# A change to a kernel

A Trainium2 kernel in raw Bass. Each change is traced through the code before it is run; then its result is given, and at the end why.

## The inputs

From the reference program:

~~~python
D_MODEL = 1024
BATCH = 1
SEQ = 512
DEPTH = 1
PLE_DIM = 256
M_HEADS = 4
M_HEAD_DIM = 128
M_WIDTH = M_HEADS * M_HEAD_DIM
M_CONV = 4
M_CHUNK = 64
DA_HEADS = 4
DA_HEAD_DIM = 64
DA_V_DIM = 2 * DA_HEAD_DIM
DA_QK_WIDTH = DA_HEADS * 2 * DA_HEAD_DIM
DA_WIDTH = DA_HEADS * DA_V_DIM
Q_BLOCK = 128
REL_BUCKETS = 32
REL_MAX_DIST = 128
D_FF = 2816
FFN_CONV = 3
N_BRANCHES = 2
EPS = 1e-6
NEG_BIG = -1e30
SPLITS = (M_WIDTH, M_WIDTH, M_WIDTH, M_WIDTH, M_HEADS, M_HEADS,
          DA_QK_WIDTH, DA_QK_WIDTH, DA_WIDTH, N_BRANCHES * D_MODEL)
IN_COLS = sum(SPLITS)
_first_inputs = first_inputs
DEPTH_2 = 2
N_MIXERS = 3
BLOCK = 128
NORM_EPS = 1e-6
SB_HEADS = 16
SB_HEAD_DIM = 64
SB_WIDTH = SB_HEADS * SB_HEAD_DIM
MLA_HEADS = 8
MLA_NOPE_DIM = 128
MLA_ROPE_DIM = 64
MLA_QK_DIM = MLA_NOPE_DIM + MLA_ROPE_DIM
MLA_V_DIM = 128
MLA_Q_RANK = 256
MLA_KV_RANK = 128
MLA_WIDTH = MLA_HEADS * MLA_V_DIM
ROPE_THETA = 10000.0
SWA_HEADS = 16
SWA_KV_HEADS = 4
SWA_HEAD_DIM = 64
H_A = 8
def setup_inputs(seed=0):
    out = dict(first_inputs(seed))
    for name, value in second_inputs(seed + 1).items():
        if name != "x":
            out[name + "_2"] = value
    for name, value in third_inputs(seed + 2).items():
        if name != "x":
            out[name + "_3"] = value
    return out
def setup_inputs(seed=0):
    import zlib
    import numpy as np
    out = dict(_drawn_inputs(seed))
    spreads = {}
    factors = {'m_conv_b': 7.518,
     'norm_ple_g': 8.0,
     'l0_norm_2': 8.0,
     'l1_norm_2': 8.0,
     'l1_q_a_norm_2': 8.0,
     'l1_kv_a_norm_2': 8.0,
     'l1_q_head_norm_2': 8.0,
     'l1_k_head_norm_2': 8.0,
     'norm_post_g_3': 23.424,
     'b_ada_3': 8.0,
     'norm_pre_g_3': 8.0,
     'sgu_ln_g_3': 6.527,
     'sgu_ln_b_3': 6.444,
     'sgu_b_3': 6.519,
     'fox_b_f_3': 3.939,
     'gnorm_a_g_3': 5.737,
     'gnorm_b_g_3': 5.94}
    for name, (base, spread) in spreads.items():
        noise = np.random.default_rng([zlib.crc32(name.encode()), seed]).standard_normal(out[name].shape)
        drawn = base * np.exp(spread * noise) if base else spread * noise
        out[name] = __import__('jax').numpy.asarray(drawn.astype(out[name].dtype))
    for name, factor in factors.items():
        out[name] = (out[name] * factor).astype(out[name].dtype)
    return out
~~~

## The kernel

This version passes the check below. Parts that the changes do not touch are left out, as marked.

~~~python
from contextlib import ExitStack
import numpy as np
import concourse.bass as bass
from concourse import mybir
F32 = mybir.dt.float32
F32R = mybir.dt.float32r
ALU = mybir.AluOpType
ACT = mybir.ActivationFunctionType
AX = mybir.AxisListType
P = 128
S = 512
D = 1024
DT = D // P
NQ = S // P
# ... lines 15 to 24 left out
MLA_HEADS, MLA_ROPE = 8, 64
MLA_QK = 128 + MLA_ROPE
Q_RANK, KV_RANK = 256, 128
FOX_HEADS, FOX_D = 8, 64
# ... lines 29 to 36 left out
PCOLS = dict(
# ... lines 38 to 40 left out
    eps=1, eps2=1, eps_da=1, rel=4)
# ... lines 42 to 61 left out
G_FF = G_FFN2 + 3 * CH
G_U, G_VG, G_FV, G_FQK, G_OUT4 = (G_FF + 1, G_FF + 4), G_FF + 2, G_FF + 5, G_FF + 7, G_FF + 11
FOX_TILES = FOX_HEADS * NQ
# ... lines 65 to 72 left out
G_FFN3 = G_OUT4 + 4
NPANEL = G_FFN3 + 3 * CH
ARENA_N = 17472
def build(nc, x_in, p_in, par_in, con_in, hot_in, rows_in, sguw_in, w_in, ada_in, rel_tmp, out, stage):
    with ExitStack() as ctx:
# ... lines 78 to 80 left out
        def sem(name):
            if name not in sems:
                sems[name] = ctx.enter_context(nc.semaphore(name))
            return sems[name]
# ... lines 85 to 87 left out
        YH = sb("YH", [P, DT, S], F32R)
        YL = sb("YL", [P, DT, S], F32R)
# ... lines 90 to 98 left out
        COLS = sb("COLS", [P, 64])
        SHIFT = sb("SHIFT", [P, 48], F32R)
        ARENA = sb("ARENA", [P, ARENA_N])
        PS = ctx.enter_context(nc.psum_tensor("PS", [P, 8, S], F32))
        PSF = PS[:, :, :].rearrange("p b n -> p (b n)")
        def par(name, i=0, rows=slice(0, P)):
            return PAR[rows, bass.ds(POFF[name] + i, 1)]
        def con(name):
            return CON[:, COFF[name]:COFF[name] + CCOLS[name]]
        IDENT, ONES, CAUSAL, NEGM = (con(n) for n in ("ident", "ones", "causal", "neg"))
# ... lines 109 to 122 left out
            def tiles(self, k, n=S):
                return self(k * n).rearrange("p (k n) -> p k n", k=k)
# ... lines 125 to 166 left out
        RAW = QKT0 = a.tiles(4)
        QKT = [QKT0, a.tiles(4)]
        RK, KBASE = a(S), a(S)
        PB, PT = a.tiles(2), a.tiles(2)
        RQ = PB[:, 0, :]
        a = Carve()
        GSQ = ARENA[:, 0:8 * S].rearrange("p (k n) -> p k n", k=8)
        UG, VGT, FV = a.tiles(4), a.tiles(NQ, 512), a.tiles(NQ, 512)
        LNB, SGW, SGB = a.tiles(2), a(1024).rearrange("p (h i) -> p h i", h=8), a(512).rearrange("p (q i) -> p q i", q=4)
        YA, YB = a.tiles(4), a.tiles(4)
        FQ, FK = a.tiles(2), a.tiles(2)
# ... lines 178 to 183 stand in the diff
            return PS[rows, b, :]
        @block.sync
        def _(sp):
            sp.dma_start(PAR[:, :], par_in).then_inc(sem("par_dma"), 16)
            sp.dma_start(WT[0][:, 0:PANEL // 2], w_in[0][:, 0:PANEL // 2]).then_inc(sem("w_dma0"), 16)
            for q in range(4):
                sp.dma_start(X[:, 2 * q:2 * q + 2, :], x_in[:, 2 * q:2 * q + 2, :]).then_inc(sem(f"x_dma{q}"), 16)
            sp.dma_start(CON[:, :], con_in).then_inc(sem("con_dma"), 16)
            sp.dma_start(WT[1][:, :], w_in[1]).then_inc(sem("w_dma1"), 16)
            def panel(g, s):
                sp.wait_ge(sem("w_lo"), g - 1)
# ... lines 195 to 241 left out
        def _(pe):
            n = dict(sq=0, acc=0, h=0, pending=False)
            tiles = [0]
            def open_panel(g):
                pe.wait_ge(sem("w_lo"), g + 1)
                return g
            def take():
                t = tiles[0]
                tiles[0] += 1
                b = t % 2
                if t >= 2:
                    pe.wait_ge(sem(f"a_free{b}"), t // 2)
                return b
            def exact3(o, w, r, first, last):
                i0 = nc.tensor.matmul(o, w[0], r[0], start=first, stop=False, skip_group_check=True)
                nc.tensor.matmul(o, w[0], r[1], start=False, stop=False, skip_group_check=True)
                i2 = nc.tensor.matmul(o, w[1], r[0], start=False, stop=last, skip_group_check=True)
# ... lines 259 to 265 left out
            def feature_tiles(g, s, kt, ncol, rh, rl, cols, base=0, first_of_panel=True, bank=None, done="a_done"):
# ... lines 267 to 275 left out
            def token_tiles(g, s, kt, ncol, width, nt):
                per = S // width
                for t0 in range(0, NQ, per):
                    for c in range(0, ncol, width):
# ... lines 280 to 288 left out
                        i2.then_inc(sem("a_done"), 1)
            h_hi, h_lo = (lambda k: HH[:, k, :]), (lambda k: HL[:, k, :])
            y_hi, y_lo = (lambda k: YH[:, k, :]), (lambda k: YL[:, k, :])
            def square(k):
                pe.wait_ge(sem("sq_ready"), n["sq"] + k + 1)
                i = nc.tensor.matmul(psb(3), ONES, SQP[:, k, :], start=k == 0, stop=k == DT - 1, skip_group_check=True)
# ... lines 295 to 297 left out
            def post_sum(bank, meanwhile):
# ... lines 299 to 302 left out
                for k in range(POST_ACC, DT):
# ... lines 304 to 306 left out
                    for t in range(NQ):
                        m = nc.tensor.matmul(PS[:, bank + t, 0:1], part[:, P * t:P * (t + 1)], ONES[:, 0:1], start=k == POST_ACC,
                                             stop=k == DT - 1, skip_group_check=True)
# ... lines 310 to 313 left out
            def shift_sums(g, c, m, o, opens=False):
                pe.wait_ge(sem("shift_ready"), 1)
                for k in range(DT):
                    w, v = wtile(g % 2, DT, 256, k, c, c + P) if g != G_FF else wtile(g % 2, DT, P, k, c, c + P), \
                        SHIFT[:, 16 * m + 2 * k:16 * m + 2 * k + 2]
                    i0 = nc.tensor.matmul(PS[:, o, 0:2], w[0], v, start=k == 0, stop=False, skip_group_check=True)
                    nc.tensor.matmul(PS[:, o, 0:2], w[1], v, start=False, stop=k == DT - 1, skip_group_check=True)
# ... lines 321 to 334 left out
            def raw_tile(g, c, b, src=(HH, HL), ncol=256, opens=False, sums=None, last=False, shift=None, warm=0):
# ... lines 336 to 339 left out
                for k in range(DT):
                    h_tile(k)
                    w = wtile(s, DT, ncol, k, c, c + P)
                    i0 = nc.tensor.matmul(psb(b), w[0], src[0][:, k, :], start=k == 0, stop=False, skip_group_check=True)
                    i1 = nc.tensor.matmul(psb(b), w[0], src[1][:, k, :], start=False, stop=False, skip_group_check=True)
                    i2 = nc.tensor.matmul(psb(b), w[1], src[0][:, k, :], start=False, stop=k == DT - 1, skip_group_check=True)
# ... lines 346 to 349 left out
                    if sums == "tiles":
# ... lines 351 to 353 left out
                i2.then_inc(sem("a_done"), 1)
# ... lines 355 to 370 left out
            def out_gemm(g0, src, ready):
                for g in range(g0, g0 + 4):
                    open_panel(g)
                    for c in (0, P):
# ... lines 375 to 381 left out
                        i2.then_inc(sem("a_done"), 1)
# ... lines 383 to 385 left out
            def out_step(g, src, ready, c, b, k):
                pe.wait_ge(sem(ready), k + 1)
                i0, i2 = exact3(psb(b), wtile(g % 2, 8, 256, k, c, c + P), (src[0][:, k, :], src[1][:, k, :]), k == 0, k == DT - 1)
                if c == 0 and k == 0:
                    used(g, i0)
                if k == DT - 1:
                    i2.then_inc(sem("a_done"), 1)
# ... lines 393 to 438 left out
            def vd_tile(q, half):
# ... lines 440 to 450 left out
                i2.then_inc(sem("a_done"), 1)
# ... lines 452 to 477 left out
            def da_panel(v):
# ... lines 479 to 482 left out
                for step in range(DA_STEPS[i], DA_STEPS[i + 1]):
# ... lines 484 to 491 left out
                    if k == DT - 1:
                        i2.then_inc(sem("a_done"), 1)
            def da_score(v):
# ... lines 495 to 499 left out
                for c in range(2):
                    r = slice(64 * c, 64 * c + 64)
                    m = nc.tensor.matmul(PS[:, b + c, 0:w], QB_[r, h % 2, P * j:w], KB_[r, h % 2, 0:w], start=True, stop=False,
                                         skip_group_check=True)
                pe.wait_ge(sem("dbias_ready"), h + 1)
                o = 512 * (h % 2) + 384 - P * j
                for c in range(2):
                    for part in (LBH, LBL):
                        m = nc.tensor.matmul(PS[:, b + c, 0:w], FLIP_R, part[:, o:o + w], start=False, stop=part is LBL,
                                             skip_group_check=True)
# ... lines 510 to 520 left out
            def da_squares(h):
                b = take()
                pe.wait_ge(sem("dsq_ready"), h + 1)
                nc.tensor.matmul(psb(b), ONES, SQB_, start=True, stop=True).then_inc(sem("a_done"), 1)
# ... lines 525 to 559 left out
            def ffn(g0, sums="one", shift=None, raws=2, src=(HH, HL)):
                t0 = tiles[0]
                def up(c, par_g):
                    raw = isinstance(c, int) and c == 0
                    for q in range(4):
# ... lines 565 to 570 left out
                        if not (isinstance(t, int) and t < 2):
                            pe.wait_ge(sem(f"a_free{b}"), (t0 + q) // 2 + 2 * c)
                        if raw and q < raws:
                            raw_tile(g, P * (q % 2), b, src, opens=q % 2 == 0 and (q > 0 or sums != "tiles"), sums=None if q else sums,
                                     last=src[0] is HH and q == raws - 1,
                                     shift=None if shift is None or (sums == "tiles" and not q) else (shift, SHIFT_BANKS[shift][q]),
                                     warm=WARM if sums == "tiles" and not q else 0)
# ... lines 578 to 585 left out
                        i2.then_inc(sem("a_done"), 1)
# ... lines 587 to 628 left out
            for p in range(SB_PAIRS):
                pe.wait_ge(sem("sqk_ready"), 2 * (p + 1))
                for i in (1, 3, 2, 0):
                    if p and i == 0:
                        pe.wait_ge(sem("so_read"), p)
                    for e in range(2):
                        b0, r = 2 + 3 * e, slice(64 * e, 64 * e + 64)
                        z = PSF[:, S * b0 + ZOFF[i]:S * b0 + ZOFF[i] + BLK[i]]
                        nc.tensor.matmul(z, SK_[r, p % 2, P * i:P * (i + 1)], SQ_[r, p % 2, P * i:S], start=i != 3, stop=False,
                                         skip_group_check=True)
# ... lines 639 to 649 left out
                else:
                    open_panel(G_OUT2)
                    ob = take(), take()
# ... lines 653 to 668 left out
                if p < SB_PAIRS - 1:
                    for k in range(5, 8):
                        i0, i2 = exact3(psb(bk), wtile(g % 2, 8, 256, k, P, 2 * P), (h_hi(k), h_lo(k)), False, k == 7)
                    i2.then_inc(sem("a_done"), 1)
                pe.wait_ge(sem("sa_ready"), 2 * p + 2)
                for i in range(NQ):
                    for e in range(2):
                        w = 2 * p + e
                        m = nc.tensor.matmul(PS[64 * e:64 * e + 64, 2, P * i:S], SV[:, i, 64 * w:64 * w + 64],
                                             AZ[e][:, ZOFF[i]:ZOFF[i] + BLK[i]], start=i == 0, stop=i == NQ - 1, skip_group_check=True)
                m.then_inc(sem("so_ready"), 1)
            for e in range(2):
                out_step(G_OUT2, (YH, YL), "sy_ready", P * e, ob[e], DT - 1)
            for g in range(G_OUT2 + 1, G_OUT2 + 4):
                open_panel(g)
# ... lines 684 to 689 left out
            for k0, k1 in ((0, 2), (2, 3)):
# ... lines 691 to 693 left out
                m.then_inc(sem("a_done"), 1)
            for g in range(G_MLG + 1, G_MLG + 4):
                raw_panel(g)
            def mla_v(t0, t1):
                s = G_MLV % 2
                for t in range(t0, t1):
                    for c in range(2):
                        b = take()
                        i0, i2 = exact3(psb(b), (YH[:, LAT + 2, P * t:P * (t + 1)], YL[:, LAT + 2, P * t:P * (t + 1)]),
# ... lines 703 to 705 left out
                        i2.then_inc(sem("a_done"), 1)
            def mla_proj(h, rope):
                g = mlh(h)
                ql = (lambda k: YH[:, LAT + k, :]), (lambda k: YL[:, LAT + k, :])
                kl = (lambda k: YH[:, LAT + 2, :]), (lambda k: YL[:, LAT + 2, :])
                if rope:
                    feature_tiles(g, g % 2, 2, 256, *ql, (P,), first_of_panel=False)
                else:
                    open_panel(g)
                    feature_tiles(g, g % 2, 2, 256, *ql, (0,))
                    feature_tiles(g, g % 2, 1, P, *kl, (0,), base=512, first_of_panel=False)
            def mla_sums(h):
                b = take()
                pe.wait_ge(sem("hc_ready"), h + 1)
                for k in (0, 2):
                    for t in range(NQ):
                        m = nc.tensor.matmul(PS[:, b, 2 * k + t:2 * k + t + 1], SQR[:, k, P * t:P * (t + 1)], ONES[:, 0:1],
                                             start=True, stop=True, skip_group_check=True)
                m.then_inc(sem("a_done"), 1)
            def mla_spread(h):
                b = take()
                pe.wait_ge(sem("hdiag_ready"), h + 1)
                for t in range(NQ):
                    m = nc.tensor.matmul(PS[:, b, P * t:P * (t + 1)], ONES, RK[:, P * t:P * (t + 1)], start=True, stop=True,
                                         skip_group_check=True)
                m.then_inc(sem("a_done"), 1)
            def mla_score(v):
                h, j = divmod(v, NQ)
# ... lines 734 to 738 left out
                if v >= 2:
                    pe.wait_ge(sem("pe_exp"), v - 1)
                nc.tensor.matmul(o, QK[:, 0, q], QK[:, 2, k], start=True, stop=False, skip_group_check=True)
                nc.tensor.matmul(o, QK[:, 1, q], QK[:, 3, k], start=False, stop=False, skip_group_check=True)
                nc.tensor.matmul(o[:, P * j:P * (j + 1)], IDENT_R, NEGM_R, start=False, stop=True, skip_group_check=True)\
                    .then_inc(sem("s_ready"), 1)
            def mla_values(v):
                h, j = divmod(v, NQ)
# ... lines 747 to 749 left out
                for kb in range(j + 1):
                    m = nc.tensor.matmul(PS[:, 6 + h % 2, P * j:P * (j + 1)], LV[:, kb, P * h:P * (h + 1)], PT[:, v % 2, P * kb:P * (kb + 1)],
                                         start=kb == 0, stop=kb == j, skip_group_check=True)
                if j == NQ - 1:
                    m.then_inc(sem("o_ready"), 1)
# ... lines 755 to 757 left out
            open_panel(G_MLV)
# ... lines 759 to 764 left out
            n["att"] = NQ * MLA_HEADS
            ob = {}
            mla_score(0)
            for v in range(n["att"]):
                h, j = divmod(v, NQ)
                if v + 1 < n["att"]:
                    mla_score(v + 1)
                if j == 0 and h + 1 < MLA_HEADS:
                    mla_sums(h + 1)
                if j == 1 and h + 1 < MLA_HEADS:
                    mla_spread(h + 1)
                if j >= 2 and h + 2 < MLA_HEADS:
                    mla_proj(h + 2, j == 3)
                pe.wait_ge(sem("pn_ready"), v + 1)
                if v >= 2:
                    pe.wait_ge(sem("pt_ready"), v - 1)
                for kb in range(j + 1):
                    m = nc.tensor.transpose(PS[:, 4 + v % 2, P * kb:P * (kb + 1)], PB[:, v % 2, P * kb:P * (kb + 1)], IDENT)
# ... lines 783 to 785 left out
            mla_values(n["att"] - 1)
            out_gemm(G_OUT3, (YH, YL), "mly_ready")
            ffn(G_FFN2, shift=0)
            def shift_ahead(g, m):
                open_panel(g)
# ... lines 791 to 793 left out
            raw_tile(G_FF, 0, take(), ncol=P, sums="tiles", warm=WARM)
            g = open_panel(G_U[0])
# ... lines 796 to 806 left out
            for q in range(4):
                b = take()
                for t in range(NQ):
                    for e in range(2):
                        hd = 2 * q + e
                        m = nc.tensor.matmul(PS[64 * e:64 * e + 64, b, P * t:P * (t + 1)], VGT[:, t, 64 * hd:64 * hd + 64], SGW[:, hd, :],
                                             start=True, stop=True, skip_group_check=True)
                m.then_inc(sem("a_done"), 1)
            fq = dict(b=0)
            def fox_panel(v):
# ... lines 817 to 820 left out
                for step in range(FOX_STEPS[i], FOX_STEPS[i + 1]):
                    c, k = divmod(step, DT)
                    if step == 0:
                        open_panel(g)
# ... lines 825 to 829 left out
                    if k == DT - 1:
                        i2.then_inc(sem("a_done"), 1)
            def fox_score(v):
                w, j = divmod(v, NQ)
                p, e = divmod(w, 2)
                r, q, k = slice(64 * e, 64 * e + 64), slice(P * j, P * (j + 1)), slice(0, P * (j + 1))
                o = PS[:, 2 + v % 2, k]
                pe.wait_ge(sem("fqk_ready"), 2 * (p + 1))
                pe.wait_ge(sem("pe_exp"), n["att"] + v - 1)
                nc.tensor.matmul(o, FQ[r, p % 2, q], FK[r, p % 2, k], start=True, stop=False, skip_group_check=True)
                nc.tensor.matmul(o, LBH[:, S + w:S + w + 1].to_broadcast([P, P]), LBH[:, k], start=False, stop=False,
                                 skip_group_check=True)
# ... lines 842 to 856 stand in the diff
                    m = nc.tensor.matmul(psb(b), ONES, GSQ[:, 4 * q + k, :], start=k == 0, stop=k == 3)
                return m
            n["att"] = NQ * MLA_HEADS
            fox_panel(-1)
            pe.wait_ge(sem("ncum_ready"), 1)
            fox_score(0)
            for v in range(FOX_TILES):
                j = v % NQ
                if v + 1 < FOX_TILES:
                    fox_score(v + 1)
                fox_panel(v)
                if v == 6:
                    gate_sums(0, range(4), take()).then_inc(sem("a_done"), 1)
                if v >= FOX_TILES - 8:
                    e, k = divmod(v - FOX_TILES + 8, 4)
                    if k == 0:
                        if e == 0:
# ... lines 874 to 890 stand in the diff
            for g in range(G_OUT4 + 1, G_OUT4 + 4):
                open_panel(g)
                feature_tiles(g, g % 2, 8, 256, y_hi, y_lo, (0, P))
            post_sum(2, lambda: shift_ahead(G_FFN3, 2))
            ffn(G_FFN3, sums="tiles", shift=2)
            def last_add(k, src):
                m = nc.tensor.matmul(psb(LAST_BANKS[k]), IDENT, src[:, k, :], start=src is X, stop=src is not X, skip_group_check=True)
                if src is not X:
                    m.then_inc(sem("last_added"), 1)
            post_sum(0, lambda: (last_add(0, X), last_add(1, X)))
            for k in range(LAST):
# ... lines 902 to 906 left out
        def _(act):
            n = dict(nt=0, ms=0, acc=0, ru=0, rr=0, att=0, x=0)
            tiles = [0]
            def f(o, i, fn, **kw):
                return nc.scalar.activation(o, i, fn, **kw)
# ... lines 912 to 919 left out
            def take():
                t = tiles[0]
                tiles[0] += 1
                act.wait_ge(sem("a_done"), t + 1)
                return t % 2
            def skip(k):
                tiles[0] += k
            def free(i, b):
                i.then_inc(sem(f"a_free{b}"), 1)
# ... lines 929 to 951 left out
            def post_root(bank):
                act.wait_ge(sem("ms_ready"), n["ms"])
                f(COLS[:, 40:44], PS[:, bank:bank + NQ, 0], ACT.Sqrt, scale=1.0 / D, bias=par("eps")).then_inc(sem("root_ready"), 1)
# ... lines 955 to 960 left out
            def sqrt_ahead():
                f(COLS[:, 31:32], par("eps"), ACT.Sqrt)
            def root():
                act.wait_ge(sem("ms_ready"), n["ms"])
                f(NRS, psb(3), ACT.Sqrt, scale=1.0 / D, bias=par("eps")).then_inc(sem("root_ready"), 1)
# ... lines 966 to 970 left out
            def normalise(shift=None, last=None, meanwhile=None):
                for k in range(DT):
                    act.wait_ge(sem("nt_ready"), n["nt"] + k + 1)
                    if last is not None:
                        if k < DT - 1:
                            act.wait_ge(sem("raw_used"), n["ru"] + k + 1)
                        else:
                            act.wait_ge(sem("a_done"), last + 1)
                    if shift is None:
                        i = nc.scalar.copy(HH[:, k, :], NT[:, k % 3, :])
                    else:
                        i = f(HH[:, k, :], NT[:, k % 3, :], ACT.Identity, bias=shift(k))
# ... lines 983 to 988 left out
            def out_gemm(g0, gain):
                for q in range(4):
                    next_panel(g0 + q)
                    skip(2)
# ... lines 993 to 1010 left out
            raw(lambda k: par("norm_mix", k))
# ... lines 1012 to 1014 left out
            skip(1)
# ... lines 1016 to 1027 left out
            f(LROW[4][0:4, :], LROW[4][0:4, :], ACT.Ln, bias=1.0).then_inc(sem("lf_ready"), 1)
# ... lines 1029 to 1042 left out
            skip(2 * M_HEADS)
# ... lines 1044 to 1085 left out
            f(MCOL[:, 3, :], MCOL[:, 3, :], ACT.Sqrt, scale=1.0 / P).then_inc(sem("mrs_ready"), 1)
# ... lines 1087 to 1090 left out
            def qk_copy(g, Q, K, w, name, scale=1.0):
                next_panel(g)
                for dst, sc in ((Q, scale), (K, 1.0)):
                    b = take()
                    f(dst[:, w % 2, :], psb(b), ACT.Copy, scale=sc).then_inc(sem(f"a_free{b}"), 1)
# ... lines 1096 to 1186 left out
            def ffn(g0, conv, shift=None, opened=False):
# ... lines 1188 to 1190 left out
                def mid(c):
                    for q in range(2):
# ... lines 1193 to 1195 left out
                        else:
                            act.wait_ge(sem("a_done"), t0 + 4 * c + q + 1)
# ... lines 1198 to 1258 left out
            def raw_final(k):
                fresh(k)
                f(YH[:, k, :], X[:, k, :], ACT.Copy, scale=COLS[:, 32 + k:33 + k]).then_inc(sem("hh_ready"), 1)
# ... lines 1262 to 1264 left out
                f(SQ2[:, (k - 1) % 2, :] if k else ACC2, X[:, k, :], ACT.Square, scale=par("norm_final", k)).then_inc(sem("sq_ready2"), 1)
            act.wait_ge(sem("gg_ready"), 1)
            for k in range(DT):
# ... lines 1268 to 1272 left out
                f(PSG[:, k % 2, :], psb(b), ACT.Sigmoid).then_inc(sem(f"a_free{b}"), 1)
# ... lines 1274 to 1280 left out
            f(NRS, NRS, ACT.Sqrt, scale=1.0 / D, bias=par("eps2")).then_inc(sem("root_ready"), 1)
            f(FIRST, psb(3), ACT.Sqrt, scale=1.0 / D, bias=par("eps")).then_inc(sem("first_ready"), 1)
# ... lines 1283 to 1295 left out
            for p in range(SB_PAIRS):
# ... lines 1297 to 1303 left out
                for e in range(2):
                    f(AZ[e], AZ[e], ACT.Ln, bias=1.0).then_inc(sem("sln_ready"), 1)
# ... lines 1306 to 1323 left out
            out_gemm(G_OUT2, lambda k: par("l1_norm", k))
# ... lines 1325 to 1342 left out
            free(f(RQ, psb(b), ACT.Sqrt, scale=1.0 / Q_RANK, bias=par("eps")), b)
            b = take()
            free(f(RK, psb(b), ACT.Sqrt, scale=1.0 / KV_RANK, bias=par("eps")), b)
# ... lines 1346 to 1353 left out
            def mla_proj(h, kinds="qkr"):
                for k, g in ((0, "qn_g"), (2, "kn_g")):
# ... lines 1356 to 1359 left out
                    free(f(QKT[h % 2][:, k, :], psb(b), ACT.Copy, scale=par(g)), b)
# ... lines 1361 to 1363 left out
            def mla_root(h):
                b = take()
                free(f(COLS[:, 32 + 8 * (h % 2):40 + 8 * (h % 2)], PS[:, b, 0:8], ACT.Sqrt, scale=1.0 / MLA_QK, bias=par("eps")), b)
                act.drain().then_inc(sem("hroot_ready"), 1)
            def mla_exp(v):
                h, j = divmod(v, NQ)
# ... lines 1370 to 1373 left out
                f(PB[:, v % 2, 0:P * (j + 1)], PS[:, 2 + v % 2, 0:P * (j + 1)], ACT.Exp, scale=COLS[:, c:c + 1],
                  bias=COLS[:, 16 + j:17 + j], accum_out=COLS[:, j:j + 1]).then_inc(sem("pe_exp"), 1)
# ... lines 1376 to 1381 left out
            skip(1)
            next_panel(mlh(1))
            mla_proj(1)
            n["att"] = NQ * MLA_HEADS
            mla_exp(0)
            for v in range(n["att"]):
                h, j = divmod(v, NQ)
                if j == 2 and h + 2 < MLA_HEADS:
                    mla_proj(h + 2, "q")
                if j == 1 and h + 1 < MLA_HEADS:
                    skip(1)
                if v + 1 < n["att"]:
                    mla_exp(v + 1)
                if j == 0 and h + 1 < MLA_HEADS:
                    mla_root(h + 1)
                if j == 2 and h + 2 < MLA_HEADS:
                    mla_proj(h + 2, "k")
                if j == 3 and h + 2 < MLA_HEADS:
# ... lines 1400 to 1402 left out
                if j == 3 and h + 2 < MLA_HEADS:
# ... lines 1404 to 1410 left out
            skip(1)
            next_panel(G_U[0])
            b = take_raw()
            free(f(UG[:, 0, :], psb(b), ACT.Gelu_apprx_tanh, bias=COLS[:, 28:29]), b)
            def u_last():
                b = take_raw()
                free(f(UG[:, 1, :], psb(b), ACT.Gelu_apprx_tanh, bias=COLS[:, 29:30]), b)
                next_panel(G_VG)
            normalise(lambda k: MOD[:, 24 + k:25 + k], last=tiles[0], meanwhile=u_last)
            act.dma_start(LNB, rows_in[:, 0:1024].rearrange("p (k n) -> p k n", k=2)).then_inc(sem("rows_dma"), 16)
# ... lines 1421 to 1425 left out
            f(NCUM[0:8, :], NCUM[0:8, :], ACT.Ln, bias=1.0).then_inc(sem("fl_ready"), 1)
# ... lines 1427 to 1437 left out
            f(STAT[:, 40:44], STAT[:, 40:44], ACT.Sqrt, bias=par("eps")).then_inc(sem("lr_ready"), 1)
            for q in range(2):
                v_panel(G_FV + q, FV, 256 * q)
            qk_copy(G_FQK, FQ, FK, 0, "fqk_ready")
            skip(4)
# ... lines 1443 to 1450 left out
                    free(nc.scalar.copy((FQ if i == 2 else FK)[:, p % 2, :], psb(b)), b)
                if i == 6:
                    act.drain().then_inc(sem("fqk_ready"), 2)
            def fox_exp(v):
                j = v % NQ
                act.wait_ge(sem("nm_ready"), n["att"] + v + 1)
                act.wait_ge(sem("ptr_ready"), n["att"] + v - 1)
                f(PB_[:, v % 2, 0:P * (j + 1)], PS[:, 2 + v % 2, 0:P * (j + 1)], ACT.Exp, scale=FOX_D ** -0.5,
                  bias=COLS[:, 16 + j:17 + j], accum_out=COLS[:, j:j + 1]).then_inc(sem("pe_exp"), 1)
            def gate_square(q, k, src):
                f(GSQ[:, 4 * q + k, :], src[:, k, :], ACT.Square).then_inc(sem("gsq_ready"), 1)
# ... lines 1462 to 1468 stand in the diff
                act.drain().then_inc(sem("groot_ready"), 1)
            n["att"] = NQ * MLA_HEADS
            fox_panel(-1)
            fox_exp(0)
            for v in range(FOX_TILES):
                j = v % NQ
                if v + 1 < FOX_TILES:
                    fox_exp(v + 1)
                fox_panel(v)
                if 2 <= v < 6:
                    act.wait_ge(sem("ya_ready"), 1)
# ... lines 1480 to 1486 stand in the diff
                act.wait_ge(sem("ptr_ready"), n["att"] + v + 1)
                nc.scalar.copy(PT_[:, v % 2, 0:P * (j + 1)], PS[:, 4 + v % 2, 0:P * (j + 1)]).then_inc(sem("pt_ready"), 1)
            act.wait_ge(sem("fo_read"), 4)
            gate_square(1, 3, YB)
            gate_root(1)
            for k in range(4):
                act.wait_ge(sem("gn_ready"), k + 1)
                nc.scalar.copy(YH[:, 4 + k, :], YB[:, k, :]).then_inc(sem("gh_ready"), 1)
            for q in range(4):
                next_panel(G_OUT4 + q)
                skip(2)
# ... lines 1498 to 1511 left out
        def _(dve):
            n = dict(root=0, hh=0, sq=0, att=0)
            tiles = [0]
            ts, tt, stt = nc.vector.tensor_scalar, nc.vector.tensor_tensor, nc.vector.scalar_tensor_tensor
            def take():
                t = tiles[0]
                tiles[0] += 1
                dve.wait_ge(sem("a_done"), t + 1)
                return t % 2
            def skip(k):
                tiles[0] += k
            def free(i, b):
                i.then_inc(sem(f"a_free{b}"), 1)
# ... lines 1525 to 1564 left out
            def split(src, k, done=None):
                nc.vector.tensor_copy(YH[:, k, :], src)
                dve.drain()
                i = tt(YL[:, k, :], src, YH[:, k, :].bitcast(F32), ALU.subtract)
# ... lines 1569 to 1590 left out
            def conv(dst, b, taps, bias, w):
                ts(dst, psb(b), w(taps - 1), bias, ALU.mult, ALU.add)
# ... lines 1593 to 1600 left out
            mix = lambda k: par("norm_mix", k)
# ... lines 1602 to 1609 left out
            free(ts(li, PS[0:4, b, :], par("b_i", 0, slice(0, 4)), None, ALU.add), b)
# ... lines 1611 to 1615 left out
            ts(z, z, par("b_f", 0, slice(0, 4)), None, ALU.add)
            dve.drain()
            log_sigmoid_begin(z, az, "az_ready")
            ts(z, z, 0.0, None, ALU.min)
# ... lines 1620 to 1633 left out
            ts(nm, li, -1.0, None, ALU.mult)
# ... lines 1635 to 1637 left out
            skip(2 + 4)
            def m_conv(h, q):
# ... lines 1640 to 1643 left out
                i = conv(CQ[:, q, :], b, M_CONV, par("conv_b", k), lambda j: par("conv_w", 8 * j + k))
# ... lines 1645 to 1740 left out
            def da_softmax(v):
# ... lines 1742 to 1746 left out
                ts(COLS[:, 16 + p:18 + p], COLS[:, 20 + p:22 + p], -1.0, None, ALU.mult).then_inc(sem("dnm_ready"), 1)
# ... lines 1748 to 1836 left out
            def ffn(gain, shift, conv_on, dst, m=0):
# ... lines 1838 to 1844 left out
                def raw_gate(q):
                    dve.wait_ge(sem("a_done"), t0 + q + 1)
# ... lines 1847 to 1850 left out
                def up(c, q0=0, q1=4):
                    if conv_on:
                        for q in range(q0, q1):
                            b = (t0 + q) % 2
                            dve.wait_ge(sem("a_done"), t0 + 4 * c + q + 1)
# ... lines 1856 to 1863 left out
                    else:
                        dve.drain()
                        for q in range(2):
                            dve.wait_ge(sem("a_done"), t0 + 4 * c + 2 + q + 1)
# ... lines 1868 to 2062 left out
            def mla_diag(h):
# ... lines 2064 to 2068 left out
                tt(RK.rearrange("p (t n) -> p t n", t=NQ), IDENT.unsqueeze(1).to_broadcast([P, NQ, P]),
                   COLS[:, c + 4:c + 8].unsqueeze(2).to_broadcast([P, NQ, P]), ALU.mult).then_inc(sem("hdiag_ready"), 1)
                ts(COLS[:, c:c + 4], COLS[:, c:c + 4], MLA_QK ** -0.5, None, ALU.mult)
# ... lines 2072 to 2078 left out
            def mla_softmax(v):
                h, j = divmod(v, NQ)
# ... lines 2081 to 2084 left out
                ts(COLS[:, 16 + j:17 + j], COLS[:, 20 + j:21 + j], COLS[:, c:c + 1], -1.0, ALU.mult, ALU.mult).then_inc(sem("nm_ready"), 1)
            def mla_scale(v):
                h, j = divmod(v, NQ)
                dve.wait_ge(sem("pe_exp"), v + 1)
                nc.vector.reciprocal(COLS[:, 4 + j:5 + j], COLS[:, j:j + 1])
                dve.drain()
                ts(PB[:, v % 2, 0:P * (j + 1)], PB[:, v % 2, 0:P * (j + 1)], COLS[:, 4 + j:5 + j], None, ALU.mult).then_inc(sem("pn_ready"), 1)
            def mla_out(h):
                dve.wait_ge(sem("o_ready"), h + 1)
# ... lines 2094 to 2096 left out
            skip(2)
            mla_rope(0)
            skip(4)
            mla_diag(0)
            skip(4)
            mla_keys(0)
            skip(2)
# ... lines 2104 to 2106 left out
            for v in range(NQ * MLA_HEADS):
                h, j = divmod(v, NQ)
                if v + 1 < NQ * MLA_HEADS:
# ... lines 2110 to 2112 left out
                    if j == 2 and h + 1 < MLA_HEADS:
                        mla_keys(h + 1)
                    mla_scale(v + 1)
                if j == 0 and h + 1 < MLA_HEADS:
                    mla_diag(h + 1)
                if j == 2 and h + 2 < MLA_HEADS:
                    skip(2)
                if j == 3 and h + 2 < MLA_HEADS:
                    mla_rope(h + 2)
            mla_out(MLA_HEADS - 1)
            n["att"] = NQ * MLA_HEADS
# ... lines 2124 to 2128 left out
            def post_factor():
# ... lines 2130 to 2134 left out
                tt(NRS.rearrange("p (t n) -> p t n", t=NQ), IDENT.unsqueeze(1).to_broadcast([P, NQ, P]),
# ... lines 2136 to 2165 left out
            z = YB[0:8, 1, :]
            free(ts(z, PS[0:8, b, :], COLS[0:8, 30:31], par("fox_bf", 0, slice(0, 8)), ALU.add, ALU.add), b)
# ... lines 2168 to 2176 left out
            ts(z, z, 0.0, None, ALU.min)
            nc.vector.memset(YB[0:8, 0, :], 1.0)
# ... lines 2179 to 2182 left out
            nc.vector.tensor_tensor_scan(NCUM[0:8, :], YB[0:8, 0, :], z, 0.0, ALU.mult, ALU.add)
            dve.drain()
            ts(NCUM[0:8, :], NCUM[0:8, :], -float(FOX_D) ** 0.5, None, ALU.mult)
# ... lines 2186 to 2195 left out
            skip(4)
# ... lines 2197 to 2209 left out
            for t in range(NQ):
                ts(VGT[:, t, :], VGT[:, t, :], STAT[:, 24 + 2 * t:25 + 2 * t], STAT[:, 44 + t:45 + t], ALU.subtract, ALU.mult)
            dve.drain()
            for t in range(NQ):
                tt(VGT[:, t, :], VGT[:, t, :], LNB[:, 0, :], ALU.mult)
            dve.drain()
            for t in range(NQ):
                tt(VGT[:, t, :], VGT[:, t, :], LNB[:, 1, :], ALU.add).then_inc(sem("ln_ready"), 1)
            skip(2 + 4 + 2)
            for q in range(4):
                b = take()
                bias = SGB[:, q, :].unsqueeze(1).to_broadcast([P, NQ, P])
                free(tt(YA[:, q, :].rearrange("p (t i) -> p t i", t=NQ), PS[:, b, :].rearrange("p (t i) -> p t i", t=NQ), bias, ALU.add), b)
            dve.wait_ge(sem("ug_ready"), 1)
            dve.drain()
            for q in range(4):
                i = tt(YA[:, q, :], YA[:, q, :], UG[:, q, :], ALU.mult)
            dve.drain().then_inc(sem("ya_ready"), 1)
            def fox_softmax(v):
                j = v % NQ
                dve.wait_ge(sem("s_ready"), n["att"] + v + 1)
# ... lines 2231 to 2243 stand in the diff
                dve.drain()
            n["att"] = NQ * MLA_HEADS
            fox_softmax(0)
            for v in range(FOX_TILES):
                if v + 1 < FOX_TILES:
# ... lines 2249 to 2261 stand in the diff
            for k in range(5):
                if k < 4:
                    stt(out=YB[:, k, :], in0=YB[:, k, :], scalar=par("gn_b", k), in1=LNB[:, 1, :], op0=ALU.mult, op1=ALU.mult)\
                        .then_inc(sem("gn_ready"), 1)
                if k:
                    dve.wait_ge(sem("gh_ready"), k)
                    dve.drain()
                    tt(YL[:, 3 + k, :], YB[:, k - 1, :], YH[:, 3 + k, :].bitcast(F32), ALU.subtract).then_inc(sem("gy_ready"), 1)
            for k in range(DT):
                b = take()
                free(nc.vector.tensor_copy(ACC[:, k, :], psb(b)), b)
                new()
# ... lines 2274 to 2299 left out
def weight_stream(a):
# ... lines 2301 to 2328 left out
    vp = pack(ukv, [cols(*[(256 * h + P, 256 * h + 256) for h in range(MLA_HEADS)])])
    qp = pack(uq, [cols((MLA_QK * h, MLA_QK * h + MLA_QK), (MLA_QK * h + 160, MLA_QK * h + 192), (MLA_QK * h + 128, MLA_QK * h + 160))
                   for h in range(MLA_HEADS)])
    kp = pack(ukv, [cols((256 * h, 256 * h + P)) for h in range(MLA_HEADS)])
    for h in range(MLA_HEADS):
# ... lines 2334 to 2350 left out
def param_table(a):
# ... lines 2352 to 2369 left out
    t[:, POFF["eps"]] = EPS
# ... lines 2371 to 2432 left out
~~~

## The check

Each version is built for the chip and then run in the instruction-level simulator with its race detector on. The run must end, and the outputs must be finite and agree with the reference within bounds. A version can fail by a data race, a semaphore race, a deadlock, NaN or inf, wrong values, a read of memory that it has not written, or a refusal by the build. The simulator fills memory that was never written with NaN and refuses most reads of bytes that still belong to an earlier tile.

## Change 1, to the kernel above

~~~diff
--- before.py
+++ after.py
@@ -178,6 +178,7 @@
         PB_, PT_ = a.tiles(2), a.tiles(2)
         NCUM = YB[:, 2, :]
         STAT = a(64)
+        OTF = a.tiles(NQ, P)
         n_panels = NPANEL
         block = ctx.enter_context(nc.Block())
         def psb(b, rows=slice(0, P)):
@@ -842,15 +843,21 @@
                 nc.tensor.matmul(o[:, q], IDENT_R, NEGM_R, start=False, stop=True, skip_group_check=True).then_inc(sem("s_ready"), 1)
             def fox_values(v):
                 w, j = divmod(v, NQ)
-                p, e = divmod(w, 2)
+                c = P * j + 64 * (w % 2)
                 pe.wait_ge(sem("pt_ready"), n["att"] + v + 1)
-                if p >= 2:
-                    pe.wait_ge(sem("fo_read"), p - 1)
+                if v >= 2:
+                    pe.wait_ge(sem("fn_ready"), v - 1)
                 for kb in range(j + 1):
-                    m = nc.tensor.matmul(PS[64 * e:64 * e + 64, 6 + p % 2, P * j:P * (j + 1)], FV[:, kb, 64 * w:64 * w + 64],
-                                         PT_[:, v % 2, P * kb:P * (kb + 1)], start=kb == 0, stop=kb == j, skip_group_check=True)
-                if j == NQ - 1:
-                    m.then_inc(sem("o_ready"), 1)
+                    m = nc.tensor.matmul(PS[:, 6, c:c + 64], PT_[:, v % 2, P * kb:P * (kb + 1)], FV[:, kb, 64 * w:64 * w + 64],
+                                         start=kb == 0, stop=kb == j, skip_group_check=True)
+                m.then_inc(sem("fo_ready"), 1)
+            def fox_turn(p):
+                pe.wait_ge(sem("fn_ready"), 8 * (p + 1))
+                if p:
+                    pe.wait_ge(sem("fo_read"), p)
+                for t in range(NQ):
+                    m = nc.tensor.transpose(PS[:, 7, P * t:P * (t + 1)], OTF[:, t, :], IDENT)
+                m.then_inc(sem("ft_ready"), 1)
             def gate_sums(q, ks, b):
                 for k in ks:
                     pe.wait_ge(sem("gsq_ready"), 4 * q + k + 1)
@@ -874,17 +881,20 @@
                             open_panel(G_OUT4)
                         ob[e] = take()
                     out_step(G_OUT4, (YH, YL), "gy_ready", P * e, ob[e], k)
-                pe.wait_ge(sem("pn_ready"), n["att"] + v + 1)
+                pe.wait_ge(sem("pe_exp"), n["att"] + v + 1)
                 pe.wait_ge(sem("pt_ready"), n["att"] + v - 1)
                 for kb in range(j + 1):
                     m = nc.tensor.transpose(PS[:, 4 + v % 2, P * kb:P * (kb + 1)], PB_[:, v % 2, P * kb:P * (kb + 1)], IDENT)
                 m.then_inc(sem("ptr_ready"), 1)
                 if v:
                     fox_values(v - 1)
-            pe.wait_ge(sem("fo_read"), 3)
-            gate_sums(1, range(3), 6)
+                if v >= 9 and v % 8 == 1:
+                    fox_turn(v // 8 - 1)
+            pe.wait_ge(sem("pe_exp"), n["att"] + FOX_TILES)
+            gate_sums(1, range(3), 2)
             fox_values(FOX_TILES - 1)
-            gate_sums(1, (3,), 6).then_inc(sem("gsum_ready"), 1)
+            fox_turn(3)
+            gate_sums(1, (3,), 2).then_inc(sem("gsum_ready"), 1)
             for e in range(2):
                 for k in range(4, DT):
                     out_step(G_OUT4, (YH, YL), "gy_ready", P * e, ob[e], k)
@@ -1462,7 +1472,7 @@
             def gate_root(q):
                 if q:
                     act.wait_ge(sem("gsum_ready"), 1)
-                    f(LNB[:, 1, :], psb(6), ACT.Sqrt, scale=1.0 / 512, bias=par("eps"))
+                    f(LNB[:, 1, :], psb(2), ACT.Sqrt, scale=1.0 / 512, bias=par("eps"))
                 else:
                     b = take()
                     free(f(LNB[:, 0, :], psb(b), ACT.Sqrt, scale=1.0 / 512, bias=par("eps")), b)
@@ -1480,7 +1490,7 @@
                     gate_square(0, v - 2, YA)
                 if v == 6:
                     gate_root(0)
-                if v >= 8 and v % 8 == 1:
+                if v >= 8 and v % 8 == 3:
                     p = v // 8 - 1
                     act.wait_ge(sem("fo_read"), p + 1)
                     gate_square(1, p, YB)
@@ -2231,13 +2241,16 @@
                 nc.vector.tensor_reduce(COLS[:, 20 + j:21 + j], PS[:, 2 + v % 2, 0:P * (j + 1)], AX.X, ALU.max)
                 dve.drain()
                 ts(COLS[:, 16 + j:17 + j], COLS[:, 20 + j:21 + j], -(FOX_D ** -0.5), None, ALU.mult).then_inc(sem("nm_ready"), 1)
-                dve.wait_ge(sem("pe_exp"), n["att"] + v + 1)
+            def fox_scale(v):
+                w, j = divmod(v, NQ)
+                c = 64 * (w % 2)
+                dve.wait_ge(sem("fo_ready"), v + 1)
                 nc.vector.reciprocal(COLS[:, 4 + j:5 + j], COLS[:, j:j + 1])
                 dve.drain()
-                ts(PB_[:, v % 2, 0:P * (j + 1)], PB_[:, v % 2, 0:P * (j + 1)], COLS[:, 4 + j:5 + j], None, ALU.mult).then_inc(sem("pn_ready"), 1)
+                ts(OTF[:, j, c:c + 64], PS[:, 6, P * j + c:P * j + c + 64], COLS[:, 4 + j:5 + j], None, ALU.mult).then_inc(sem("fn_ready"), 1)
             def fox_out(p):
-                dve.wait_ge(sem("o_ready"), MLA_HEADS + 2 * p + 2)
-                nc.vector.tensor_copy(YB[:, p, :], psb(6 + p % 2)).then_inc(sem("fo_read"), 1)
+                dve.wait_ge(sem("ft_ready"), p + 1)
+                nc.vector.tensor_copy(YB[:, p, :], psb(7)).then_inc(sem("fo_read"), 1)
             def gate_root(q):
                 dve.wait_ge(sem("groot_ready"), q + 1)
                 nc.vector.reciprocal(LNB[:, q, :], LNB[:, q, :])
@@ -2249,13 +2262,17 @@
                     fox_softmax(v + 1)
                 if v == 7:
                     gate_root(0)
-                if v and v % 8 == 0:
+                if v >= 9 and v % 8 == 2:
                     fox_out(v // 8 - 1)
+                if v >= 2:
+                    fox_scale(v - 2)
                 if 8 < v < 13:
                     k = v - 9
                     stt(out=YA[:, k, :], in0=YA[:, k, :], scalar=par("gn_a", k), in1=LNB[:, 0, :], op0=ALU.mult, op1=ALU.mult)
                     dve.drain()
                     split(YA[:, k, :], k, "gy_ready")
+            fox_scale(FOX_TILES - 2)
+            fox_scale(FOX_TILES - 1)
             fox_out(3)
             skip(2 * 4 - 2 + 1)
             gate_root(1)
~~~

### Trace

1. The diff, in order.
- Line 178 hunk: adds `OTF = a.tiles(NQ, P)`, 512 fp32 per partition at the end of the fox arena.
- `fox_values`: operands swap (`PT_` stationary, `FV` moving). The output is `PS[:, 6, c:c + 64]`, always bank 6. The wait is now `fn_ready >= v - 1`, and every tile increments `fo_ready`.
- `fox_turn(p)`: new. It transposes OTF into bank 7 and increments `ft_ready`.
- PE loop: the transpose waits on `pe_exp` in place of `pn_ready`. `fox_turn` runs at v = 9, 17, 25 and after the loop. `gate_sums(1, ...)` moves from bank 6 to bank 2.
- ACT: `gate_root(1)` reads bank 2, and `gate_square(1, p, YB)` moves to v = 11, 19, 27.
- DVE: `fox_softmax` loses its wait, reciprocal and scaling. `fox_scale(v)` reads bank 6 into OTF, lagging two iterations. `fox_out` reads bank 7 at v = 10, 18, 26 and at the end.

2. Does OTF fit? In fp32 words: UG and VGT 4096, FV 6144, LNB 7168, SGW 8192, SGB 8704, YA and YB 12800, FQ and FK 14848, PB_ and PT_ 16896, STAT 16960, OTF 17472. `ARENA_N = 17472`, so the last byte is at 69888 of 69888. GSQ aliases UG and VGT only. The body of `Carve` is left out, but the total does not exceed the array.

3. Is the new arithmetic right? `PT_` holds [keys, queries], `FV` holds [keys, 64], so the output is [128 queries, 64]. For w = 1, j = 3, c = 384 + 64 = 448, ending at 512, the end of the bank. The softmax divisor is one value per query, now one per partition: `COLS[:, 4 + j:5 + j]`. After the transpose, rows 64e..64e+63 hold head 2p+e, and columns P*t hold query block t, the old YB layout. Moving the division past the value product leaves the mathematics unchanged. `fox_scale` has one PSUM tensor input and an SBUF pointer scalar, which VectorE may take.

4. Can `COLS[:, j]` be overwritten before `fox_scale(v)` reads it? `fox_exp(v + 4)` writes the same column and waits for `nm_ready` of tile v+4, produced in DVE iteration v+3. `fox_scale(v)` sits in iteration v+2, and its reciprocal is followed by `dve.drain()`. This hazard is closed. The first value reaches DVE through `pe_exp`, the transpose, `pt_ready` and `fo_ready`.

5. Do PB_ and PT_ keep their guards? `fox_exp(v)` waits for `ptr_ready` n+v-1, so the transpose of tile v-2 is finished. The PE transpose now follows `pe_exp` of its own tile. The copy into PT_ for v waits on transpose v, which PE issues after `fox_values(v - 2)`; matmuls complete in program order. Both close.

6. Is OTF overwritten too soon? Pair 0 fills it with `fox_scale(0..7)`, the last in DVE iteration 9. PE at v = 9 runs `fox_turn(0)` after `fn_ready >= 8`. DVE iteration 10 runs `fox_out(0)`, which waits `ft_ready >= 1`, before `fox_scale(8)` writes OTF again. That line order closes it. Bank 7 is rewritten at v = 17 after `fo_read >= 1`.

7. Deadlock? At v = 9 PE needs scale(7), whose DVE iteration needs score(10), issued earlier in the same PE iteration, and `fo_ready` 8 from PE iteration 8. ACT at v = 11 needs `fo_read` 1 from DVE iteration 10, whose softmax needs only score(11). At the end, values(31) needs `fn_ready` 30, which is scale(29) in DVE iteration 31. Scales 30 and 31 then give 32 for `fox_turn(3)`; `fox_out(3)`, `gate_square(1, 3, YB)` and the last gate sum follow. No cycle appears. The old `o_ready` and `pn_ready` increments have no printed waiter left after the fox section.

8. Gate sums in bank 2: the wait is `pe_exp` n+32, so exp(30), the last reader of bank 2, is done, and its max came earlier through `nm_ready`. The open group spans values(31) in bank 6 and `fox_turn(3)` in bank 7, so no other `start` clears its bits. ACT reads after `gsum_ready`; the later `post_sum(2, ...)` follows output steps that depend on `gy_ready`, hence on that root.

9. Is bank 6 shared between PE and DVE without order? The old code alternated `6 + p % 2`, and DVE read a bank only after its pair was finished. Now every tile writes bank 6 on all 128 partitions, and DVE reads bank 6 on all 128 partitions. Take values(5): its wait is `fn_ready >= 4`, so scales 0 to 3 are finished. Scale(4) is not included. It needs only `fo_ready >= 5`, from values(4), already met. It reads columns 0..63 (w = 1, j = 0 gives 64..127 exactly) while values(5) writes 192..255.

10. Correction to step 9: for v = 4, c = 64, so the read is columns 64..127 only. The bytes differ from 192..255, but the bank and quadrants are identical.

11. Could another wait order scale(4) before values(5)? PE iteration 6 issues score(7), transpose(6), values(5). DVE iteration 6 issues softmax(7), then scale(4). Softmax(7) needs score(7), so scale(4) starts after the head of that PE iteration. Transpose(6) waits on exp(6), which needs softmax(6), from DVE iteration 5, before scale(4). Values(5) waits `pt_ready` of tile 5, which ACT supplies without scale(4). Neither side waits for the other, so the DVE read of bank 6 and the PE write of bank 6 may run together. At v = 1 there is no `fn_ready` wait at all: values(1) and scale(0) stand the same way, as do values(31) and scale(30).

12. The Trainium skill's PSUM page states that a TensorE write and a VectorE access in one bank and quadrant collide even at disjoint columns, with no arbitration, and that the guard must be by bank. The new wait would suffice for two alternating banks or for reuse of bytes eight tiles later, but not for one bank.

13. Weighing: space, layout, WAR on OTF and COLS, and progress all close. The one open fault is the unordered PE write and DVE read in bank 6, recurring at nearly every tile. The remaining uncertainty is whether the detector judges by bank or only by bytes; by bytes the accesses are disjoint. The forecast is a PSUM bank conflict, met first around values(1) against `fox_scale(0)`.

Verdict before the run: it fails with a data race (chance of passing: 36 in 100).

### Result

The version failed with a data race.

~~~text
PsumBankConflict: PSUM bank conflict (core 0): DVE READ(PS) and the earlier PE WRITE(PS) both use PSUM bank 6, partitions 0-31, and nothing orders them: the earlier instruction is PE instruction #8728 and engine DVE is only synchronized with PE instructions through #8717.
Prior Instruction I-7730 :  PE Matmult out=[dt.float32@PS_set+3200:[[4096, 128], [1, 64]]] in=[dt.float32@ARENA_set+4608:[[17472, 128], [1, 64]], dt.float32@ARENA_set+16512:[[17472, 128], [1, 128]]] start_tensor_calc=False stop_tensor_calc=True tile_size=(128, 128) tile_position=(0, 0)  update:S[fo_ready]++1
Current Instruction I-14422 : DVE TensorScalarPtr out=[dt.float32@ARENA_set+16960:[[17472, 128], [1, 64]]] in=[dt.float32@PS_set+3072:[[4096, 128], [1, 64]], dt.float32@COLS_set+4:[[64, 128], [1, 1]]] op0=AluOpType.mult reverse0=False op1=AluOpType.bypass reverse1=False apply_transpose=False is_tensor_scalar_addr=False is_scalar_tensor_tensor=False is_tensor_tensor_scan=False negate_second_output=False  update:S[fn_ready]++1
~~~

## Trying a fix

Steps 9 to 11 name this fault. The write at PS+3200 is column 128 of bank 6, `fox_values(1)`; the read at PS+3072, with output ARENA+16960, is `fox_scale(0)`. DVE stands at PE #8717, before #8728. The repair must finish scale(v-1) before values(v).

~~~diff
--- before.py
+++ after.py
@@ -846,6 +846,6 @@
                 c = P * j + 64 * (w % 2)
                 pe.wait_ge(sem("pt_ready"), n["att"] + v + 1)
-                if v >= 2:
-                    pe.wait_ge(sem("fn_ready"), v - 1)
+                if v:
+                    pe.wait_ge(sem("fn_ready"), v)
                 for kb in range(j + 1):
                     m = nc.tensor.matmul(PS[:, 6, c:c + 64], PT_[:, v % 2, P * kb:P * (kb + 1)], FV[:, kb, 64 * w:64 * w + 64],
~~~

Values(v) now follows scale(v-1), and scale(v) already follows values(v) through `fo_ready`, so bank 6 alternates strictly. The new risk is a cycle: scale(v-1) stands in DVE iteration v+1 behind softmax(v+2), whose score PE issues earlier in its iteration v+1. `fox_out(0)` needs `ft_ready` from iteration 9, and values(31) needs only scale(30). No cycle appears. No space is added; accuracy or a hidden fault in left-out lines remains possible. Chance of passing: 86 in 100.

The patched version passed the check.

The run confirms that with `fn_ready >= v` scale(v-1) is finished before values(v) reuses bank 6; the patched version was not run on a chip. The patch cures the fault and gives up the overlap of values(v) with scale(v-1). "The repair must finish scale(v-1)" holds only while both share a bank. "values(31) needs only scale(30)" is false: it also waits for `pt_ready`.

## Why change 1 failed

The Trainium skill's PSUM page decides it: accesses by two engines must be kept apart by bank and quadrant, and disjoint columns do not help. Before the change, pairs alternated banks 6 and 7; DVE read a bank only after `o_ready`, and `fo_read` held back its reuse. A chip would be exposed as well: by that page the overlap raises `PSUM_COLLISION` and mostly corrupts colliding reads. It was not run on silicon.

The trace in hindsight. The forecast was right. Steps 9 to 12 decided it, and step 13 named the reported pair.

Step 9 is false where it says of scale(4) "It reads columns 0..63": w = 1, j = 0 gives c = 64, so 64..127, as step 10 corrected. Step 11's list for PE iteration 6 omits `gate_sums(0, range(4), take())`; its `gsq_ready` wait does not cover scale(4), and who releases the bank for its `take()` rests partly on left-out panel lines.

The failing result settles the doubt in step 13: for accesses by two engines in PSUM the checker judges by bank and partitions, not bytes. Step 2 rested on the left-out body of `Carve`; the message's 16960 confirms where OTF starts. Step 11 rested partly on left-out panel lines. The patched version passed, which bears out that steps 2, 3 and 7 hid no second fault that the check would catch.

To carry over. When a matmul's output is moved into one PSUM bank that VectorE drains with a lag, check that each wait covers the last read of that bank and quadrant, not just of the same columns; where the tiles share quadrants and VectorE reads each tile on that tile's own increment, a wait that trails by two tiles needs at least two alternating banks, and a single bank needs a wait for the read of the tile just before.
